# A change to a kernel

A Trainium2 kernel in raw Bass for eight cores. Each change is traced through the code before it is run; then its result is given, and at the end why.

## The reference

~~~python
import jax, jax.numpy as jnp
from jax import lax
import numpy as np
D_MODEL = 1024
BATCH = 8
SEQ = 2048
DEPTH = 1
D_MIX = D_MODEL
RET_WIDTH = D_MIX // 2
POOL_WIDTH = D_MIX - RET_WIDTH
RET_HEADS = 4
RET_HEAD_DIM = RET_WIDTH // RET_HEADS
RET_CHUNK = 128
ROPE_BASE = 10000.0
POOL_WINDOWS = (2, 4, 8, 16)
POOL_GROUPS = len(POOL_WINDOWS)
POOL_GROUP_DIM = POOL_WIDTH // POOL_GROUPS
IN_COLS = 4 * RET_WIDTH + POOL_WIDTH
N_GROUPS = 4
EXPERTS_PER_GROUP = 8
N_EXPERTS = N_GROUPS * EXPERTS_PER_GROUP
TOP_K_INNER = 2
D_EXPERT = 256
ALPHA = (2.0 * DEPTH) ** 0.25
BETA = (8.0 * DEPTH) ** -0.25
LN_EPS = 1e-5
kernel_name = "hymba_retention_pool_hiermoe_deepnorm_adaln"
def _layer_norm(x, w=None, b=None):
    xf = x.astype(jnp.float32)
    mu = jnp.mean(xf, axis=-1, keepdims=True)
    var = jnp.mean(jnp.square(xf - mu), axis=-1, keepdims=True)
    y = (xf - mu) * lax.rsqrt(var + LN_EPS)
    if w is not None:
        y = y * w.astype(jnp.float32) + b.astype(jnp.float32)
    return y.astype(x.dtype)
def _rotary(t, cos, sin):
    t1, t2 = jnp.split(t, 2, axis=-1)
    return jnp.concatenate([t1 * cos - t2 * sin, t1 * sin + t2 * cos], axis=-1)
def _retention(q, k, v):
    B, S, H, Dh = q.shape
    nc = S // RET_CHUNK
    lg = jnp.log1p(-jnp.exp2(-5.0 - jnp.arange(H, dtype=jnp.float32)))
    qc = q.reshape(B, nc, RET_CHUNK, H, Dh)
    kc = k.reshape(B, nc, RET_CHUNK, H, Dh)
    vc = v.reshape(B, nc, RET_CHUNK, H, Dh)
    i = jnp.arange(RET_CHUNK, dtype=jnp.float32)
    rel = i[:, None] - i[None, :]
    dmat = jnp.where(rel[None] >= 0, jnp.exp(jnp.maximum(rel, 0.0)[None] * lg[:, None, None]), 0.0)
    scores = jnp.einsum('bnchd,bnmhd->bnhcm', qc, kc) * dmat[None, None]
    intra = jnp.einsum('bnhcm,bnmhd->bnchd', scores, vc)
    k_decay = jnp.exp((RET_CHUNK - 1.0 - i)[None, :] * lg[:, None])
    kv = jnp.einsum('bnmhd,hm,bnmhe->nbhde', kc, k_decay, vc)
    chunk_decay = jnp.exp(RET_CHUNK * lg)[None, :, None, None]
    def step(state, kv_n):
        return state * chunk_decay + kv_n, state
    _, prev = lax.scan(step, jnp.zeros((B, H, Dh, Dh), jnp.float32), kv)
    q_decay = jnp.exp((i + 1.0)[:, None] * lg[None, :])
    cross = jnp.einsum('bnchd,nbhde,ch->bnche', qc, prev, q_decay)
    return (intra + cross).reshape(B, S, H, Dh)
def _multi_scale_pool(p):
    B, S, _ = p.shape
    pf = p.astype(jnp.float32)
    cs = jnp.concatenate([jnp.zeros((B, 1, POOL_WIDTH), jnp.float32), jnp.cumsum(pf, axis=1)], axis=1)
    t = jnp.arange(S)
    outs = []
    for g, w in enumerate(POOL_WINDOWS):
        lo_c, hi_c = g * POOL_GROUP_DIM, (g + 1) * POOL_GROUP_DIM
        csg = cs[:, :, lo_c:hi_c]
        upper = csg[:, 1:]
        lower = jnp.pad(csg[:, :S - w + 1], ((0, 0), (w - 1, 0), (0, 0)))
        count = jnp.minimum(t + 1, w).astype(jnp.float32)[None, :, None]
        outs.append((upper - lower) / count - pf[:, :, lo_c:hi_c])
    return jnp.stack(outs, axis=2)
def _hier_moe(u, w_group, b_group, w_router, b_router, w1, w3, w2):
    T = u.shape[0]
    gp = jax.nn.softmax((u @ w_group + b_group).astype(jnp.float32), axis=-1)
    g_prob, g_idx = lax.top_k(gp, 1)
    el = (u @ w_router + b_router).astype(jnp.float32).reshape(T, N_GROUPS, EXPERTS_PER_GROUP)
    sel = jnp.take_along_axis(el, g_idx[:, :, None], axis=1)[:, 0]
    top_v, top_i = lax.top_k(sel, TOP_K_INNER)
    cw = g_prob * jax.nn.softmax(top_v, axis=-1)
    within = jnp.einsum('tk,tke->te', cw, jax.nn.one_hot(top_i, EXPERTS_PER_GROUP, dtype=jnp.float32))
    gates = (jax.nn.one_hot(g_idx[:, 0], N_GROUPS, dtype=jnp.float32)[:, :, None] * within[:, None, :]).astype(u.dtype)
    y = jnp.zeros_like(u)
    for grp in range(N_GROUPS):
        h = jax.nn.silu(jnp.einsum('td,edf->tef', u, w1[grp])) * jnp.einsum('td,edf->tef', u, w3[grp])
        h = h * gates[:, grp, :, None]
        y = y + jnp.einsum('tef,efd->td', h, w2[grp])
    return y
def setup_inputs(seed: int = 0) -> dict:
    key = jax.random.key(seed)
    ks = jax.random.split(key, 24)
    D = D_MODEL
    nrm = jax.random.normal
    col_gain = jnp.concatenate([
        jnp.ones((2 * RET_WIDTH,), jnp.float32),
        jnp.full((RET_WIDTH,), BETA, jnp.float32),
        jnp.ones((RET_WIDTH,), jnp.float32),
        jnp.full((POOL_WIDTH,), BETA, jnp.float32),
    ])
    return {
        "x": nrm(ks[0], (BATCH, SEQ, D), jnp.float32),
        "c": nrm(ks[1], (BATCH, D), jnp.float32),
        "positions": jnp.broadcast_to(jnp.arange(SEQ, dtype=jnp.int32), (BATCH, SEQ)),
        "w_ada": nrm(ks[2], (DEPTH, D, 6 * D), jnp.float32) * D ** -0.5,
        "b_ada": 0.02 * nrm(ks[3], (DEPTH, 6 * D), jnp.float32),
        "w_in": nrm(ks[4], (DEPTH, D, IN_COLS), jnp.float32) * D ** -0.5 * col_gain,
        "ret_gn_w": 1.0 + 0.02 * nrm(ks[5], (DEPTH, RET_WIDTH), jnp.float32),
        "w_pool": nrm(ks[6], (DEPTH, POOL_GROUPS, POOL_GROUP_DIM, POOL_GROUP_DIM), jnp.float32) * POOL_GROUP_DIM ** -0.5,
        "pool_scale": 1.0 + 0.02 * nrm(ks[7], (DEPTH, POOL_WIDTH), jnp.float32),
        "w_out": nrm(ks[8], (DEPTH, D_MIX, D), jnp.float32) * D_MIX ** -0.5 * BETA,
        "ln1_w": 1.0 + 0.02 * nrm(ks[9], (DEPTH, D), jnp.float32),
        "ln1_b": 0.02 * nrm(ks[10], (DEPTH, D), jnp.float32),
        "w_group": nrm(ks[11], (DEPTH, D, N_GROUPS), jnp.float32) * D ** -0.5,
        "b_group": 0.01 * nrm(ks[12], (DEPTH, N_GROUPS), jnp.float32),
        "w_router": nrm(ks[13], (DEPTH, D, N_EXPERTS), jnp.float32) * D ** -0.5,
        "b_router": 0.01 * nrm(ks[14], (DEPTH, N_EXPERTS), jnp.float32),
        "w1": nrm(ks[15], (DEPTH, N_GROUPS, EXPERTS_PER_GROUP, D, D_EXPERT), jnp.float32) * D ** -0.5 * BETA,
        "w3": nrm(ks[16], (DEPTH, N_GROUPS, EXPERTS_PER_GROUP, D, D_EXPERT), jnp.float32) * D ** -0.5 * BETA,
        "w2": nrm(ks[17], (DEPTH, N_GROUPS, EXPERTS_PER_GROUP, D_EXPERT, D), jnp.float32) * D_EXPERT ** -0.5 * BETA,
        "ln2_w": 1.0 + 0.02 * nrm(ks[18], (DEPTH, D), jnp.float32),
        "ln2_b": 0.02 * nrm(ks[19], (DEPTH, D), jnp.float32),
    }
def reference(x, c, positions, w_ada, b_ada, w_in, ret_gn_w, w_pool, pool_scale, w_out,
              ln1_w, ln1_b, w_group, b_group, w_router, b_router, w1, w3, w2, ln2_w, ln2_b):
    B, S, D = x.shape
    inv_freq = ROPE_BASE ** (-jnp.arange(0, RET_HEAD_DIM, 2, dtype=jnp.float32) / RET_HEAD_DIM)
    ang = positions.astype(jnp.float32)[..., None] * inv_freq
    cos, sin = jnp.cos(ang)[:, :, None, :], jnp.sin(ang)[:, :, None, :]
    c_act = jax.nn.silu(c)
    for l in range(DEPTH):
        ada = (c_act @ w_ada[l] + b_ada[l])[:, None, :]
        shift1, scale1, gate1, shift2, scale2, gate2 = jnp.split(ada, 6, axis=-1)
        u = _layer_norm(x) * (1.0 + scale1) + shift1
        proj = u @ w_in[l]
        q, k, v, g, p = jnp.split(proj, [RET_WIDTH, 2 * RET_WIDTH, 3 * RET_WIDTH, 4 * RET_WIDTH], axis=-1)
        hs = (B, S, RET_HEADS, RET_HEAD_DIM)
        qr = _rotary(q.reshape(hs).astype(jnp.float32), cos, sin)
        kr = _rotary(k.reshape(hs).astype(jnp.float32), cos, sin) * RET_HEAD_DIM ** -0.5
        r = _retention(qr, kr, v.reshape(hs).astype(jnp.float32))
        r_mu = jnp.mean(r, axis=-1, keepdims=True)
        r_var = jnp.mean(jnp.square(r - r_mu), axis=-1, keepdims=True)
        r = ((r - r_mu) * lax.rsqrt(r_var + LN_EPS)).reshape(B, S, RET_WIDTH) * ret_gn_w[l]
        ret_out = jax.nn.silu(g) * r.astype(x.dtype)
        pooled = _multi_scale_pool(p).astype(x.dtype)
        pool_out = jnp.einsum('bsgc,gcd->bsgd', pooled, w_pool[l]).reshape(B, S, POOL_WIDTH) * pool_scale[l]
        mix = jnp.concatenate([ret_out, pool_out], axis=-1) @ w_out[l]
        x = _layer_norm(ALPHA * x + gate1 * mix, ln1_w[l], ln1_b[l])
        u2 = _layer_norm(x) * (1.0 + scale2) + shift2
        y = _hier_moe(u2.reshape(B * S, D), w_group[l], b_group[l], w_router[l], b_router[l],
                      w1[l], w3[l], w2[l]).reshape(B, S, D)
        x = _layer_norm(ALPHA * x + gate2 * y, ln2_w[l], ln2_b[l])
    return x
~~~

## The kernel

This version passes the check below. Parts that the changes do not touch are left out, as marked.

~~~python
import numpy as np
from contextlib import ExitStack
import concourse.bass as bass
import concourse.mybir as mybir
from concourse.bass_utils import run_bass_kernel_spmd
F32 = mybir.dt.float32
BF16 = mybir.dt.bfloat16
I32 = mybir.dt.int32
ALU = mybir.AluOpType
AF = mybir.ActivationFunctionType
AX = mybir.AxisListType
T = 2048
D = 1024
NT = 16
H = 4
NE = 32
ALPHA = 2.0 ** 0.25
LN_EPS = 1e-5
POOL_WINDOWS = (2, 4, 8, 16)
BIG = 1.0e9
TWO_PI = float(2.0 * np.pi)
CAP = 256
NOV = 15
NU = NE + NOV
NHI = 96
NSLOT = 7
NUG = 4
WORDER = (4, 1, 0, 2, 3)
ENGS = ("pe", "act", "dve", "pool", "sp")
GRAN = 16
DMA_SEMS = {"sp": 24, "pool": 24}
class Prog:
    def __init__(self):
        self.ops = []
        self.bulk = []
        self.reg = {}
        self.state = {}
        self.bounds = []
        self.regs = {}
    def region(self, name, off, n):
        self.reg[name] = (off, n)
    def _keys(self, name):
        r = self.reg.get(name)
        if r is None:
            return (name,)
        return range(r[0] // GRAN, (r[0] + r[1] + GRAN - 1) // GRAN)
    def _add(self, eng, fns, reads, writes, cost, mb, rank):
        if eng in ("act", "dve"):
            pr = [r for r in reads if r.startswith("pb")]
            reads = [r for r in reads if not r.startswith("pb")]
            writes = list(writes) + pr
        i = len(self.ops)
        preds = set()
        for name in reads:
            for k in self._keys(name):
                s = self.state.setdefault(k, [None, []])
                if s[0] is not None:
                    preds.add(s[0])
                s[1].append(i)
        for name in writes:
            for k in self._keys(name):
# ... lines 62 to 66 left out
        preds.discard(i)
        self.ops.append([eng, fns, preds, cost, mb, rank])
        return i
    def op(self, eng, fn, reads=(), writes=(), cost=0.3, rank=0.0):
        fns = fn if isinstance(fn, list) else [fn]
        return self._add(eng, fns, reads, writes, cost, None, rank)
    def dma(self, eng, fn, reads=(), writes=(), mb=0.5, cost=None, rank=0.0, chain=0, after=()):
        c = cost if cost is not None else (0.45 if eng == "sp" else 0.7)
        i = self._add(eng, [fn], reads, writes, c, mb, rank)
        self.ops[i][2].update(after)
        if chain:
            if len(self.bulk) >= chain:
                self.ops[i][2].add(self.bulk[-chain])
            self.bulk.append(i)
        return i
    def schedule(self):
        n = len(self.ops)
        succ = [[] for _ in range(n)]
        left = [0] * n
        for i, o in enumerate(self.ops):
            left[i] = len(o[2])
            for p in o[2]:
                succ[p].append(i)
        lat = {"pe": 0.45, "act": 0.2, "dve": 0.15, "pool": 0.25, "sp": 0.2}
        free = {e: 0.0 for e in ENGS}
        est = [0.0] * n
        ready = {e: [] for e in ENGS}
        for i in range(n):
            if not left[i]:
                ready[self.ops[i][0]].append(i)
        order = []
        self.starts = {}
# ... lines 99 to 136 left out
    def emit(self, nc, stack):
# ... lines 138 to 145 left out
        for i in order:
# ... lines 147 to 168 left out
            if mb is None:
                cnt[eng] += 1
                info[i] = (eng, cnt[eng], dict(sn), len(info))
                streams[eng].append((list(waits.items()), fns, eng))
            else:
                dval[key] = dval.get(key, 0) + 16
                info[i] = (key, dval[key], dict(sn), len(info))
                streams[eng].append((list(waits.items()), fns, key))
        sems = {}
        for e in ENGS:
            sems[e] = stack.enter_context(nc.semaphore("s_" + e))
        for key in dval:
            sems[key] = stack.enter_context(nc.semaphore("d_%s_%d" % (key[1], key[2])))
# ... lines 182 to 204 left out
def _consts():
# ... lines 206 to 220 left out
    amat = np.zeros((128, 3, 4, 128), np.float64)
    for g, w in enumerate(POOL_WINDOWS):
        for t in range(128):
            cnt0 = min(t + 1, w)
# ... lines 225 to 236 left out
    rcst[:, 160:192] = CAP * np.arange(32)[None, :]
    rcst[:, 192:224] = (CAP * (NE - 1) - CAP * np.arange(32))[None, :]
    rcst[:, 224:239] = np.arange(15)[None, :]
    rcst[:, 239] = m
# ... lines 241 to 249 left out
def c_act(n):
    return 0.2 + n * 0.00083
def c_dve(n):
    return 0.16 + n * 0.00105
def build_nc():
    consts, CD = _consts()
    nc = bass.Bass("TRN2", target_bir_lowering=False)
    def din(name, shape, dt=F32):
        return nc.dram_tensor(name, list(shape), dt, kind="ExternalInput").ap()
    x = din("x", [T, D])
    cols = din("cols", [128, 64])
    pos = din("pos", [1, T], I32)
    w_ada = din("w_ada", [128, 12 * 4096])
    w_in = din("w_in", [128, 5 * 4096])
    w_pool = din("w_pool", [128, 512])
    w_out = din("w_out", [128, 8192])
    ln1w = din("ln1w", [1, D]); ln1b = din("ln1b", [1, D])
    ln2w = din("ln2w", [1, D]); ln2b = din("ln2b", [1, D])
    wr = din("wr", [128, 288]); br = din("br", [1, 36])
    w123 = din("w123", [NE * 128, 6144])
    c_rt = din("rcst", [128, 256]); c_tri = din("tri", [128, 128])
    c_ident = din("ident", [128, 128]); c_perm = din("perm", [128, 128])
    c_mask = din("mask", [128, 512]); c_small = din("small", [128, 16]); c_amat = din("amat", [128, 1536])
    out = nc.dram_tensor("out", [T, D], F32, kind="ExternalOutput").ap()
    u2d = nc.dram_tensor("u2d", [T, D], BF16, kind="Internal").ap()
    ytok = nc.dram_tensor("ytok", [2 * T, D], F32, kind="Internal").ap()
    P = Prog()
    P.bounds += [("bw", NE * 128 - 1), ("bt", T - 1), ("by", 2 * T - 1)]
    X, CAT, WO, S0 = 0, 16384, 24576, 28672
    st = ExitStack()
    with st:
        M = st.enter_context(nc.sbuf_tensor("M", [128, 50648], F32))
        RC = st.enter_context(nc.sbuf_tensor("RC", [128, 1536], F32))
        G2 = st.enter_context(nc.sbuf_tensor("G2", [128, 1024], F32))
        pps = [st.enter_context(nc.psum_tensor("pp%d" % i, [128, 1024], F32)) for i in range(4)]
        def pb(i):
            return pps[i // 2][:, (i % 2) * 512:(i % 2 + 1) * 512]
        def pbb(i):
            return pb(i).bitcast(BF16)
        def pp(i):
            return pps[i][:, :]
        def B(names, off, ncol, dt=F32, pat=None, **kw):
            for nm in (names if isinstance(names, (list, tuple)) else [names]):
                P.region(nm, off, ncol)
            v = M[:, off:off + ncol]
            if dt != F32:
                v = v.bitcast(dt)
            if pat:
                v = v.rearrange(pat, **kw)
            return v
        rc_at = [0]
        def C(ncol, dt=F32):
            v = RC[:, rc_at[0]:rc_at[0] + ncol]
            rc_at[0] += ncol
            return v.bitcast(dt) if dt != F32 else v
        def dve(fn, reads, writes, cost, **kw):
            return P.op("dve", fn, reads, writes, cost, **kw)
        def act(fn, reads, writes, cost, **kw):
            return P.op("act", fn, reads, writes, cost, **kw)
        def pe(fns, reads, writes, cost, **kw):
            return P.op("pe", fns, reads, writes, cost, **kw)
        ident = C(128); identb = C(64, BF16); permb = C(64, BF16)
        colsb = C(64)
# ... lines 313 to 316 left out
        br_b = C(36); stat = C(256); gst_all = C(160); adaT = C(128); rcst = C(256); negh = C(4)
        wsl = {}
        for j, blk in enumerate(WORDER):
            wsl[blk] = B("win%d" % blk, X + j * 2048, 2048, BF16, "p (k n) -> p k n", k=8)
        uTb = [B(["uT%d_%d" % (i, k) for k in range(0)], X + 10240 + i * 2048, 2048, BF16, "p (k t) -> p k t", k=8) for i in range(2)]
        for i in range(2):
            for k in range(8):
                P.region("uT%d_%d" % (i, k), X + 10240 + i * 2048 + k * 256, 256)
        xn = [B("xn%d" % i, X + 14336 + i * 512, 512, BF16) for i in range(4)]
        ada = [B("ada%d" % i, (CAT + i * 2048) if i < 4 else (WO + (i - 4) * 2048), 2048, BF16, "p (k n) -> p k n", k=8) for i in range(6)]
        cat = []
        for t in range(NT):
            cat.append(B([], CAT + t * 512, 512, BF16, "p (k t) -> p k t", k=8))
            P.region("catlo%d" % t, CAT + t * 512, 256)
            P.region("cathi%d" % t, CAT + t * 512 + 256, 256)
        catall = M[:, CAT:CAT + 8192].bitcast(BF16).rearrange("p (n k t) -> p n k t", n=16, k=8)
        wout = B("wout", WO, 4096, BF16, "p (k d) -> p k d", k=8)
        for k in range(8):
            P.region("wout%d" % k, WO + k * 512, 512)
        s_ = S0
        cs_all = B([], s_, 2048); sn_all = B([], s_ + 2048, 2048)
        for b in range(4):
# ... lines 339 to 357 left out
        NV = 6
        vt = [B("v%d" % i, s_ + 16128 + i * 256, 256, BF16) for i in range(NV)]
        kt = [B("kt%d" % i, s_ + 17664 + i * 256, 256, BF16) for i in range(2)]
        S = B("S", s_ + 18176, 512)
        prev = [B("prev%d" % i, s_ + 18688 + i * 256, 256, BF16) for i in range(2)]
        maskT = B("maskT", s_ + 19200, 512, F32, "p (h c) -> p h c", h=4)
        sT = [B("sT%d" % i, s_ + 19712 + i * 256, 256, BF16, "p (h c) -> p h c", h=4) for i in range(2)]
        sg = [B("sg%d" % i, s_ + 20224 + i * 256, 256, BF16) for i in range(2)]
        ro = [B("ro%d" % i, s_ + 20736 + i * 256, 256, BF16) for i in range(2)]
        rn = B("rn", s_ + 21248, 512)
        amat0 = B("amat0", s_ + 21248, 512, F32, "p (g t) -> p g t", g=4)
        t_posi = B("posi", s_ + 9472, 512, I32)
        t_rr = B("rr", s_ + 10496, 512); t_nf = B("nf", s_ + 11008, 512)
        gate_b = G2[:, 0:1024]
        def ada_load(j):
            sl = j if j < 4 else 4 + j % 2
            P.dma("pool", lambda e: e.dma_start(out=ada[sl].rearrange("p k n -> p (k n)"), in_=w_ada[:, j * 4096:(j + 1) * 4096]),
                  writes=["ada%d" % sl], mb=2.0, chain=2)
        def win_load(blk):
            j = WORDER.index(blk)
            P.dma("pool", lambda e: e.dma_start(out=wsl[blk].rearrange("p k n -> p (k n)"), in_=w_in[:, j * 4096:(j + 1) * 4096]),
                  writes=["win%d" % blk], mb=2.0, chain=2)
        def x_buf(t):
            return (xie[t], "xie%d" % t) if t < 4 else (xin[t % 2], "xin%d" % (t % 2))
        def x_load(t):
            xb, kx = x_buf(t)
            P.dma("sp", lambda e: e.dma_start(out=xb, in_=x[t * 128:(t + 1) * 128, :]), writes=[kx])
        P.op("pool", lambda e: e.memset(negh, -0.5), [], ["negh"], 0.1)
        P.dma("sp", lambda e: e.dma_start(out=colsb, in_=cols), writes=["colsb"], mb=0.03)
        for j in (0, 2):
            ada_load(j)
        P.dma("sp", lambda e: e.dma_start(out=ident, in_=c_ident), writes=["ident"], mb=0.06)
        P.dma("sp", lambda e: e.dma_start(out=sm, in_=c_small), writes=["sm"], mb=0.01)
        P.op("act", lambda e: e.activation(out=cbf, in_=ccol, func=AF.Silu), ["colsb"], ["cbf"], 1.5)
        dve(lambda e: e.tensor_copy(out=identb, in_=ident), ["ident"], ["identb"], 0.23)
# ... lines 393 to 398 left out
        posi = cs_all.bitcast(I32)
        P.dma("sp", lambda e: e.dma_start(out=posi, in_=pos.partition_broadcast(128)), writes=["cs%d" % b for b in range(4)], mb=1.0)
        for b in range(4):
            bs = slice(b * 512, (b + 1) * 512)
# ... lines 403 to 416 left out
        def ada_chunk(j):
            sl = j if j < 4 else 4 + j % 2
            bank = 6 + j % 2
            c0 = j * 4
            fns = []
            for i in range(4):
                for k in range(8):
                    fns.append(lambda e, i=i, k=k: e.matmul(pb(bank)[:, i:i + 1], lhsT=ada[sl][:, k, i * 128:(i + 1) * 128], rhs=cbf[:, k:k + 1],
                                                           start=(k == 0), stop=(k == 7)))
            pe(fns, ["cbf", "ada%d" % sl], ["pb%d" % bank], 3.6)
            addv = 1.0 if j in (2, 3, 8, 9) else 0.0
            dve(lambda e: e.scalar_tensor_tensor(out=adaCol[:, c0:c0 + 4], in0=pb(bank)[:, 0:4], scalar=addv, in1=bcol[:, c0:c0 + 4], op0=ALU.add, op1=ALU.add),
# ... lines 429 to 432 left out
        def gate_row(j0, dst, key, mul):
            c0 = j0 * 4
            pe([lambda e: e.transpose(out=pb(5)[0:8, 0:128], in_=adaCol[:, c0:c0 + 8], identity=ident)],
               ["adaCol%d" % j0, "adaCol%d" % (j0 + 1), "ident"], ["pb5"], 0.3)
            dve(lambda e: e.tensor_copy(out=adaT[0:8, :], in_=pb(5)[0:8, 0:128]), ["pb5"], ["adaT"], 0.3)
            for hh in range(2):
                pe([lambda e, hh=hh, i=i: e.matmul(pb(6 + hh)[:, i * 128:(i + 1) * 128],
                                                   lhsT=ident[0:8, hh * 4 + i:hh * 4 + i + 1].to_broadcast([8, 128]),
                                                   rhs=adaT[0:8, :], start=True, stop=True) for i in range(4)],
                   ["adaT", "ident"], ["pb%d" % (6 + hh)], 1.6)
            act(lambda e: e.activation(out=dst, in_=pp(3), func=AF.Copy, scale=mul), ["pb6", "pb7"], [key], c_act(1024))
        def ln_tail(col0, key, eps, two=False):
            s1, s2, nm, rs = [stat[:, col0 + i:col0 + i + 1] for i in range(4)]
            dve(lambda e: e.tensor_scalar(out=nm, in0=s1, scalar1=-1.0 / 1024.0, scalar2=None, op0=ALU.mult), [key + "s1"], [key + "nm"], 0.13)
            dve(lambda e: e.scalar_tensor_tensor(out=rs, in0=s1, scalar=nm, in1=s2, op0=ALU.mult, op1=ALU.add), [key + "s1", key + "nm", key + "s2"], [key + "rs"], 0.15)
            dve(lambda e: e.tensor_scalar(out=rs, in0=rs, scalar1=1024.0 * eps, scalar2=None, op0=ALU.add), [key + "rs"], [key + "rs"], 0.13)
            P.op("pool", lambda e: e.tensor_tensor(out=rs, in0=rs, in1=negh[:, 0:1], op=ALU.pow), [key + "rs", "negh"], [key + "rs"], 0.65)
            return nm, rs
        def a1_tile(t):
            i = t % 4
            xb, kx = x_buf(t)
            if t >= 4:
                x_load(t)
            c0 = (t % 16) * 4
            key = "A%d" % t
            act(lambda e: e.activation(out=xn[i], in_=xb, func=AF.Square, accum_out=stat[:, c0 + 1:c0 + 2]), [kx], ["xn%d" % i, key + "s2"], 1.25)
            act(lambda e: e.activation(out=xn[i], in_=xb, func=AF.Copy, accum_out=stat[:, c0:c0 + 1]), [kx], ["xn%d" % i, key + "s1"], 1.25)
            nm, rs = ln_tail(c0, key, LN_EPS)
            dve(lambda e: e.tensor_scalar(out=xn[i], in0=xb, scalar1=nm, scalar2=rs, op0=ALU.add, op1=ALU.mult), [kx, key + "nm", key + "rs"], ["xn%d" % i], 0.81)
        def a1_block(b):
            u = uTb[b % 2]
            for j in range(4):
                bank = j % 2
                pe([lambda e, i=i, kk=kk, j=j, bank=bank: e.transpose(out=pbb(bank)[:, kk * 512 + i * 128:kk * 512 + (i + 1) * 128],
                                                      in_=xn[i][:, (2 * j + kk) * 128:(2 * j + kk + 1) * 128], identity=identb)
                    for i in range(4) for kk in range(2)],
                   ["xn%d" % i for i in range(4)] + ["identb"], ["pb%d" % bank], 0.95)
                for kk in range(2):
                    kc = 2 * j + kk
                    act(lambda e, kc=kc, kk=kk, bank=bank: e.activation(out=u[:, kc, :], in_=pbb(bank)[:, kk * 512:(kk + 1) * 512], func=AF.Identity,
                                                                        scale=adaCol[:, 8 + kc:9 + kc], bias=adaCol[:, kc:kc + 1]),
                        ["pb%d" % bank] + ["adaCol%d" % c for c in (kc // 4, 2 + kc // 4)], ["uT%d_%d" % (b % 2, kc)], 0.78)
        prc = [0]
        def pr_bank():
            prc[0] += 1
            return 2 + prc[0] % 2
        def tok_proj(t, blk):
            b = t // 4
            u = uTb[b % 2]
            bank = pr_bank()
            is_ = slice((t % 4) * 128, (t % 4 + 1) * 128)
            pe([lambda e, kc=kc: e.matmul(pb(bank), lhsT=u[:, kc, is_], rhs=wsl[blk][:, kc, :], start=(kc == 0), stop=(kc == 7)) for kc in range(8)],
               ["uT%d_%d" % (b % 2, kc) for kc in range(8)] + ["win%d" % blk], ["pb%d" % bank], 1.8)
            return bank
        def p_tile(t):
            bank = tok_proj(t, 4)
            pc = ptok[t % 2]
            pq = ptok[(t - 1) % 2]
            act(lambda e: e.activation(out=pc, in_=pb(bank), func=AF.Copy), ["pb%d" % bank], ["ptok%d" % (t % 2)], 0.62)
            fns = []
            for g in range(4):
                gs = slice(g * 128, (g + 1) * 128)
                rhs = amat0[:, g, :] if t == 0 else amat[:, 0, g, :]
                fns.append(lambda e, gs=gs, rhs=rhs: e.matmul(pb(4)[:, gs], lhsT=pc[:, gs], rhs=rhs, start=True, stop=(t == 0)))
                if t > 0:
                    fns.append(lambda e, gs=gs, g=g: e.matmul(pb(4)[:, gs], lhsT=pq[:, gs], rhs=amat[:, 1, g, :], start=False, stop=True))
            rd = ["ptok%d" % (t % 2)] + (["amat0"] if t == 0 else ["amat", "ptok%d" % ((t - 1) % 2)])
            pe(fns, rd, ["pb4"], 2.0)
            act(lambda e: e.activation(out=pooled[:, t % 4], in_=pb(4).rearrange("p (g t) -> p g t", g=4), func=AF.Copy), ["pb4"], ["pooled%d" % (t % 4)], 0.62)
        def v_tile(t):
            bank = tok_proj(t, 2)
            act(lambda e: e.activation(out=vt[t % NV], in_=pb(bank), func=AF.Copy), ["pb%d" % bank], ["v%d" % (t % NV)], 0.62)
        def pool_block(b):
            for g in range(4):
                pe([lambda e, g=g: e.matmul(pb(4), lhsT=wpool[:, g, :], rhs=pooled[:, :, g, :], start=True, stop=True)],
                   ["wpool"] + ["pooled%d" % i for i in range(4)], ["pb4"], 0.25)
                act(lambda e, g=g: e.activation(out=catall[:, b * 4:(b + 1) * 4, 4 + g, :], in_=pb(4).rearrange("p (n t) -> p n t", n=4),
                                                func=AF.Identity, scale=psc[:, g:g + 1]),
                    ["pb4", "colsb"], ["cathi%d" % (b * 4 + i) for i in range(4)], 0.7)
        ru = [0]
        def rot(b, which, h):
            u = uTb[b % 2]
            bank = pr_bank()
            hs = slice(h * 128, (h + 1) * 128)
            c = ru[0] % 2
            ru[0] += 1
            bs = slice(b * 512, (b + 1) * 512)
            pe([lambda e, kc=kc: e.matmul(pb(bank), lhsT=wsl[which][:, kc, hs], rhs=u[:, kc, :], start=(kc == 0), stop=(kc == 7)) for kc in range(8)],
               ["uT%d_%d" % (b % 2, kc) for kc in range(8)] + ["win%d" % which], ["pb%d" % bank], 1.8)
            act(lambda e: e.activation(out=qb[c], in_=pb(bank), func=AF.Copy), ["pb%d" % bank], ["qb%d" % c], 0.62)
            pe([lambda e: e.matmul(pb(4), lhsT=permb, rhs=qb[c], start=True, stop=True)], ["permb", "qb%d" % c], ["pb4"], 0.25)
            dve(lambda e: e.tensor_tensor(out=rt1[c], in0=pb(bank), in1=cs_all[:, bs], op=ALU.mult), ["pb%d" % bank, "cs%d" % b], ["rt1%d" % c], 0.69)
            dve(lambda e: e.tensor_tensor(out=rt2[c], in0=pb(4), in1=sn_all[:, bs], op=ALU.mult), ["pb4", "sn%d" % b], ["rt2%d" % c], 0.69)
            dst = (qT if which == 0 else krT)[b % 2]
            P.op("pool", lambda e: e.tensor_tensor(out=dst[:, h, :], in0=rt1[c], in1=rt2[c], op=ALU.add), ["rt1%d" % c, "rt2%d" % c],
                 ["%s%d_%d" % ("qk"[which], b % 2, h)], 1.27)
        rb = [0]
        def r_bank():
            rb[0] += 1
            return 5 + rb[0] % 2
        def ret_a(t):
            b = t // 4
            is_ = slice((t % 4) * 128, (t % 4 + 1) * 128)
            kr, qr = krT[b % 2], qT[b % 2]
            kk = ["k%d_%d" % (b % 2, h) for h in range(4)]
            kq = ["q%d_%d" % (b % 2, h) for h in range(4)]
            v = vt[t % NV]
            kv = "v%d" % (t % NV)
            hsl = [slice(h * 128, (h + 1) * 128) for h in range(4)]
            act(lambda e: e.activation(out=prev[t % 2], in_=S, func=AF.Copy), ["S"], ["prev%d" % (t % 2)], 0.63)
            b1 = r_bank()
            pe([lambda e, h=h: e.matmul(pb(b1)[:, hsl[h]], lhsT=kr[:, h, is_], rhs=qr[:, h, is_], start=True, stop=True) for h in range(4)],
               kk + kq, ["pb%d" % b1], 0.5)
            dve(lambda e: e.tensor_tensor(out=sT[t % 2], in0=pb(b1).rearrange("p (h c) -> p h c", h=4), in1=maskT, op=ALU.mult),
                ["pb%d" % b1, "maskT"], ["sT%d" % (t % 2)], 0.69)
            if t < NT - 1:
                b0 = r_bank()
                pe([lambda e, h=h: e.transpose(out=pbb(b0)[:, hsl[h]], in_=kr[:, h, is_], identity=identb) for h in range(4)],
                   kk + ["identb"], ["pb%d" % b0], 0.5)
                dve(lambda e: e.tensor_tensor(out=kt[t % 2].rearrange("p (h d) -> p h d", h=4), in0=pbb(b0)[:, 0:512].rearrange("p (h d) -> p h d", h=4),
                                              in1=vdec.unsqueeze(2).to_broadcast([128, 4, 128]), op=ALU.mult),
                    ["pb%d" % b0, "sm"], ["kt%d" % (t % 2)], 0.69)
                b2 = r_bank()
                pe([lambda e, h=h: e.matmul(pb(b2)[:, hsl[h]], lhsT=kt[t % 2][:, hsl[h]], rhs=v[:, hsl[h]], start=True, stop=True) for h in range(4)],
                   ["kt%d" % (t % 2), kv], ["pb%d" % b2], 0.5)
                for h in range(4):
                    dve(lambda e, h=h: e.scalar_tensor_tensor(out=S[:, hsl[h]], in0=S[:, hsl[h]], scalar=CD[h], in1=pb(b2)[:, hsl[h]], op0=ALU.mult, op1=ALU.add),
                        ["pb%d" % b2], ["S"], 0.29)
            bg = tok_proj(t, 3)
            act(lambda e: e.activation(out=sg[t % 2], in_=pb(bg), func=AF.Silu), ["pb%d" % bg], ["sg%d" % (t % 2)], 0.62)
            fns = []
            for h in range(4):
                fns.append(lambda e, h=h: e.matmul(pb(7)[:, hsl[h]], lhsT=sT[t % 2][:, h, :], rhs=v[:, hsl[h]], start=True, stop=False))
                fns.append(lambda e, h=h: e.matmul(pb(7)[:, hsl[h]], lhsT=qr[:, h, is_], rhs=prev[t % 2][:, hsl[h]], start=False, stop=True))
            pe(fns, ["sT%d" % (t % 2), kv, "prev%d" % (t % 2)] + kq, ["pb7"], 0.95)
            g0 = (t % 4) * 40
            gs_, gm, gr = gst_all[:, g0:g0 + 24], gst_all[:, g0 + 24:g0 + 32], gst_all[:, g0 + 32:g0 + 36]
            gk = "gs%d" % (t % 4)
            for h in range(4):
                dve(lambda e, h=h: e.bn_stats(out=gs_[:, h * 6:(h + 1) * 6], in_=pb(7)[:, hsl[h]]), ["pb7"], [gk + "s%d" % h], 0.29)
            for h in range(4):
                dve(lambda e, h=h: e.bn_aggr(out=gm[:, h * 2:(h + 1) * 2], in_=gs_[:, h * 6:(h + 1) * 6]), [gk + "s%d" % h], [gk + "m%d" % h], 0.18)
            gms = [gk + "m%d" % h for h in range(4)]
            dve(lambda e: e.tensor_tensor(out=gr, in0=gm.rearrange("p (h two) -> p h two", two=2)[:, :, 1], in1=epsq, op=ALU.add), gms + ["sm"], [gk + "r"], 0.15)
            P.op("pool", lambda e: e.tensor_tensor(out=gr, in0=gr, in1=negh, op=ALU.pow), [gk + "r", "negh"], [gk + "r"], 1.0)
            for h in range(4):
                dve(lambda e, h=h: e.tensor_scalar(out=rn[:, hsl[h]], in0=pb(7)[:, hsl[h]], scalar1=gm[:, 2 * h:2 * h + 1], scalar2=gr[:, h:h + 1],
                                                   op0=ALU.subtract, op1=ALU.mult), ["pb7", gk + "r"] + gms, ["rn"], 0.29)
            dve(lambda e: e.tensor_tensor(out=ro[t % 2], in0=rn, in1=sg[t % 2], op=ALU.mult), ["rn", "sg%d" % (t % 2)], ["ro%d" % (t % 2)], 0.69)
        def ret_b(t):
            hsl = [slice(h * 128, (h + 1) * 128) for h in range(4)]
            b3 = r_bank()
            pe([lambda e, h=h: e.transpose(out=pbb(b3)[:, hsl[h]], in_=ro[t % 2][:, hsl[h]], identity=identb) for h in range(4)],
               ["ro%d" % (t % 2), "identb"], ["pb%d" % b3], 0.5)
            act(lambda e: e.activation(out=cat[t][:, 0:4, :], in_=pbb(b3)[:, 0:512].rearrange("p (h t) -> p h t", h=4), func=AF.Copy),
                ["pb%d" % b3], ["catlo%d" % t], 0.62)
# ... lines 589 to 592 left out
        late = [P.bulk[2]]
        P.dma("pool", lambda e: e.dma_start(out=permb, in_=c_perm), writes=["permb"], mb=0.06)
        P.dma("pool", lambda e: e.dma_start(out=wpool.rearrange("p g d -> p (g d)"), in_=w_pool), writes=["wpool"], mb=0.25, after=late)
        P.dma("sp", lambda e: e.dma_start(out=amat0, in_=c_amat[:, 0:512]), writes=["amat0"], mb=0.25, after=late)
        P.dma("sp", lambda e: e.dma_start(out=amat.rearrange("p k g t -> p (k g t)"), in_=c_amat[:, 512:1536]), writes=["amat"], mb=0.5, after=late)
        a1_block(0)
        win_load(1)
        win_load(0)
        win_load(2)
        win_load(3)
        lastw = [P.bulk[-2]]
        P.dma("sp", lambda e: e.dma_start(out=maskT.rearrange("p h c -> p (h c)"), in_=c_mask), writes=["maskT"], mb=0.25, after=[early])
        P.op("pool", lambda e: e.memset(S, 0.0), [], ["S"], 0.5)
        ada_load(4)
        ada_load(5)
        for b in range(4):
            for i in range(4):
                t = b * 4 + i
                p_tile(t)
                rot(b, 1, i)
                rot(b, 0, i)
                if b < 3:
                    a1_tile(t + 4)
                if t % 2 == 1 and t < 16:
                    j = 4 + t // 2
                    ada_chunk(j)
                    if j + 2 < 12:
                        ada_load(j + 2)
                if b > 0:
                    v_tile(t - 4)
                    ret_a(t - 4)
                    if t - 5 >= 0:
                        ret_b(t - 5)
            pool_block(b)
            if b < 3:
                a1_block(b + 1)
        acc = [B("acc%d" % t, X + t * 1024, 1024) for t in range(NT)]
        xin2 = [B("xin2%d" % i, S0 + i * 1024, 1024) for i in range(2)]
        xn2 = [B("xn2%d" % i, S0 + 2048 + i * 1024, 1024) for i in range(2)]
        u2f = [B("u2f%d" % i, S0 + 4096 + i * 1024, 1024, F32, "p (k t) -> p k t", k=8) for i in range(2)]
        ln1w_b = B("ln1w", S0 + 6144, 1024); ln1b_b = B("ln1b", S0 + 7168, 1024)
        sc2_b = B("sc2b", S0 + 8192, 1024); sh2_b = B("sh2b", S0 + 9216, 1024)
        junk = B("junk", S0 + 10240, 512, BF16)
        lgt_all = B([], S0 + 10752, 576, F32, "p (n c) -> p n c", n=16)
        for t in range(NT):
            P.region("lgt%d" % t, S0 + 10752 + t * 36, 36)
        P.region("lgt", S0 + 10752, 576)
        def a5_head():
            P.dma("pool", lambda e: e.dma_start(out=wout.rearrange("p k d -> p (k d)"), in_=w_out), writes=["wout"], mb=4.2)
            gate_row(4, gate_b, "gate_b", 1.0)
            for k in range(8):
                if k < 4:
                    dve(lambda e, k=k: e.scalar_tensor_tensor(out=wout[:, k, :], in0=wout[:, k, :], scalar=gnc[:, k:k + 1], in1=gate_b, op0=ALU.mult, op1=ALU.mult),
                        ["gate_b", "colsb"], ["wout%d" % k], 1.2)
                else:
                    dve(lambda e, k=k: e.tensor_tensor(out=wout[:, k, :], in0=wout[:, k, :], in1=gate_b, op=ALU.mult), ["gate_b"], ["wout%d" % k], 1.2)
            P.dma("sp", lambda e: e.dma_start(out=ln1w_b, in_=ln1w.partition_broadcast(128)), writes=["ln1w"], after=lastw)
            P.dma("sp", lambda e: e.dma_start(out=ln1b_b, in_=ln1b.partition_broadcast(128)), writes=["ln1b"], after=lastw)
            act(lambda e: e.activation(out=ln1w_b, in_=ln1w_b, func=AF.Copy, scale=32.0), ["ln1w"], ["ln1w"], c_act(1024))
            gate_row(8, sc2_b, "sc2b", 1.0)
            gate_row(6, sh2_b, "sh2b", 1.0)
            gate_row(10, gate_b, "gate_b", 1.0 / ALPHA)
            P.dma("sp", lambda e: e.dma_start(out=rcst, in_=c_rt), writes=["rcst"], mb=0.13, after=lastw)
            P.dma("sp", lambda e: e.dma_start(out=wr_sb.rearrange("p k n -> p (k n)"), in_=wr), writes=["wr"], mb=0.15, after=lastw)
            P.dma("sp", lambda e: e.dma_start(out=br_b, in_=br.partition_broadcast(128)), writes=["brb"], mb=0.02, after=lastw)
        def a5(t):
            i = t % 2
            xb = xin2[i]
            at = acc[t]
            ka = "acc%d" % t
            P.dma("sp", lambda e: e.dma_start(out=xb, in_=x[t * 128:(t + 1) * 128, :]), writes=["xin2%d" % i])
            mp = 3 if (t >= 8 and t % 2) else 0
            mk = ["pb%d" % (2 * mp), "pb%d" % (2 * mp + 1)]
            for hh in range(2):
                pe([lambda e, kc=kc, hh=hh: e.matmul(pb(2 * mp + hh), lhsT=cat[t][:, kc, :], rhs=wout[:, kc, hh * 512:(hh + 1) * 512],
                                                     start=(kc == 0), stop=(kc == 7)) for kc in range(8)],
                   ["catlo%d" % t, "cathi%d" % t, "wout"], [mk[hh]], 1.8)
            c1, c2 = 64 + t * 4, 128 + t * 4
            k1, k2 = "L%d" % t, "M%d" % t
            dve(lambda e: e.scalar_tensor_tensor(out=at, in0=xb, scalar=ALPHA, in1=pp(mp), op0=ALU.mult, op1=ALU.add, accum_out=stat[:, c1:c1 + 1]),
                ["xin2%d" % i] + mk, [ka, k1 + "s1"], 1.32)
            act(lambda e: e.activation(out=junk, in_=at, func=AF.Square, accum_out=stat[:, c1 + 1:c1 + 2]), [ka], ["junk", k1 + "s2"], 1.25)
            nm, rs = ln_tail(c1, k1, LN_EPS)
            dve(lambda e: e.scalar_tensor_tensor(out=at, in0=at, scalar=nm, in1=ln1w_b, op0=ALU.add, op1=ALU.mult), ["ln1w", k1 + "nm"], [ka], 1.24)
            dve(lambda e: e.scalar_tensor_tensor(out=at, in0=at, scalar=rs, in1=ln1b_b, op0=ALU.mult, op1=ALU.add, accum_out=stat[:, c2:c2 + 1]),
                ["ln1b", k1 + "rs"], [ka, k2 + "s1"], 1.32)
            act(lambda e: e.activation(out=junk, in_=at, func=AF.Square, accum_out=stat[:, c2 + 1:c2 + 2]), [ka], ["junk", k2 + "s2"], 1.25)
            nm2, rs2 = ln_tail(c2, k2, LN_EPS)
            xq = xn2[i]
            kx = "xn2%d" % i
            dve(lambda e: e.scalar_tensor_tensor(out=xq, in0=at, scalar=nm2, in1=sc2_b, op0=ALU.add, op1=ALU.mult), [ka, "sc2b", k2 + "nm"], [kx], 1.24)
            dve(lambda e: e.scalar_tensor_tensor(out=xq, in0=xq, scalar=rs2, in1=sh2_b, op0=ALU.mult, op1=ALU.add), ["sh2b", k2 + "rs"], [kx], 1.24)
            P.dma("pool", lambda e: e.dma_start(out=u2d[t * 128:(t + 1) * 128, :], in_=xq), reads=[kx], writes=["u2d%d" % t], mb=0.5)
            for hf in range(2):
                pe([lambda e, kc=kc: e.transpose(out=pb(2 + kc // 4)[:, (kc % 4) * 128:(kc % 4 + 1) * 128], in_=xq[:, kc * 128:(kc + 1) * 128], identity=ident)
                    for kc in range(hf * 4, hf * 4 + 4)], [kx, "ident"], ["pb%d" % (2 + hf)], 0.8)
            act(lambda e: e.activation(out=u2f[i].rearrange("p k t -> p (k t)"), in_=pp(1), func=AF.Copy), ["pb2", "pb3"], ["u2f%d" % i], c_act(1024))
            pe([lambda e, kc=kc: e.matmul(pb(4)[:, 0:36], lhsT=u2f[i][:, kc, :], rhs=wr_sb[:, kc, :], start=(kc == 0), stop=(kc == 7)) for kc in range(8)],
               ["u2f%d" % i, "wr"], ["pb4"], 2.6)
            dve(lambda e: e.tensor_tensor(out=lgt_all[:, t, :], in0=pb(4)[:, 0:36], in1=br_b, op=ALU.add), ["pb4", "brb"], ["lgt%d" % t], 0.19)
        wbase = [S0 + 12080, S0 + 15152, S0 + 18224, CAT, CAT + 3072, CAT + 6144, CAT + 9216]
        wflat = [B("w%d" % i, o, 3072, BF16) for i, o in enumerate(wbase)]
        w1s = [M[:, o:o + 1024].bitcast(BF16).rearrange("p (k f) -> p k f", k=8) for o in wbase]
        w3s = [M[:, o + 1024:o + 2048].bitcast(BF16).rearrange("p (k f) -> p k f", k=8) for o in wbase]
        w2s = [M[:, o + 2048:o + 3072].bitcast(BF16).rearrange("p (c d) -> p c d", c=2) for o in wbase]
        ug = [B("ug%d" % i, S0 + i * 512, 512, BF16) for i in range(2 * NUG)]
        IX = S0 + 4096
        gidx = B("gidx", IX, 96, I32); sidx = B("sidx", IX + 96, 96, I32); gslot = B("gslot", IX + 192, 96); widx = B("widx", IX + 288, 16, I32)
        uTg = [B([], S0 + 4400 + i * 1024, 1024, BF16, "p (k t) -> p k t", k=8) for i in range(2)]
        for i in range(2):
            for a in range(2):
                P.region("uTg%d%d" % (i, a), S0 + 4400 + i * 1024 + a * 512, 512)
        hT = [B("hT%d" % i, S0 + 6448 + i * 256, 256, BF16, "p (c t) -> p c t", c=2) for i in range(2)]
        s_t = [B("s_t%d" % i, S0 + 6960 + i * 512, 512) for i in range(2)]
        yst = [B("yst%d" % i, S0 + 7984 + i * 1024, 1024) for i in range(4)]
        seq = list(range(6))
        rest = list(range(6, NE))
        ov = list(range(NE, NU))
        while rest or ov:
            if ov:
                seq.append(ov.pop(0))
            seq += rest[:2]
            rest = rest[2:]
        def load_w(s):
            if s >= NU:
                return
            u = seq[s]
            sl = s % NSLOT
            if u < NE:
                P.dma("pool", lambda e: e.dma_start(out=wflat[sl], in_=w123[u * 128:(u + 1) * 128, :]), writes=["w%d" % sl], mb=3.1)
            else:
                P.dma("pool", lambda e: e.indirect_dma_start(
                    out=wflat[sl], out_offset=None, in_=w123, in_offset=bass.IndirectOffsetOnAxis(ap=widx[:, u - NE:u - NE + 1], axis=0),
                    bounds_check=P.regs["bw"], oob_is_err=False), reads=["widx"], writes=["w%d" % sl], mb=0.6, cost=1.05)
        a5_head()
        for i in range(4):
            v_tile(12 + i)
            ret_a(12 + i)
            ret_b(11 + i)
            a5(2 * i)
            a5(2 * i + 1)
        ret_b(15)
        for s in range(3):
            load_w(s)
        for t in range(8, NT):
            a5(t)
            if t == 9:
                load_w(3)
            if t == 14:
                load_w(4)
        load_w(5)
        Q = S0 + 4400
# ... lines 745 to 748 left out
        SC = CAT + 9216
# ... lines 750 to 752 left out
        def sb_(off, ncol, dt=F32):
            v = M[:, Q + off:Q + off + ncol]
            return v.bitcast(dt) if dt != F32 else v
# ... lines 756 to 768 left out
        io15 = rcst[:, 224:239]; pcol = rcst[:, 239:240]; thr7 = rcst[:, 240:247]; ep1 = rcst[:, 1:33]
        P.dma("sp", lambda e: e.dma_start(out=trif, in_=c_tri), writes=["trif"], mb=0.06)
        dve(lambda e: e.memset(onesb, 1.0), [], ["onesb"], 0.1)
        dve(lambda e: e.tensor_copy(out=trib, in_=trif), ["trif"], ["trib"], 0.23)
        L4 = lgt_all[:, :, 32:36]
        g3 = lambda ap_: ap_.rearrange("p (n c) -> p n c", n=16)
        bc = lambda ap_, c: ap_.unsqueeze(2).to_broadcast([128, 16, c])
        def dv(fn, reads=(), cost=0.16, writes=("rB",)):
            dve(fn, ["rB"] + list(reads), list(writes), cost)
        def dm(fn, reads=(), cost=0.16):
            dve(fn, ["rM"] + list(reads), ["rM"], cost)
        def dw(fn, reads=(), cost=0.6):
            dve(fn, ["rW"] + list(reads), ["rW"], cost)
        for i in range(2):
            dm(lambda e, i=i: e.memset(cpad[i], 0.0))
# ... lines 784 to 819 left out
        for k, mk in enumerate((m1, m2)):
# ... lines 821 to 872 left out
        def gather(s):
            if s >= NU:
                return
            u = seq[s]
            for tt in range(2):
                b_ = (s % NUG) * 2 + tt
                col = u * 2 + tt
                P.dma("pool", lambda e, b_=b_, col=col: e.indirect_dma_start(
                    out=ug[b_], out_offset=None, in_=u2d, in_offset=bass.IndirectOffsetOnAxis(ap=gidx[:, col:col + 1], axis=0),
                    bounds_check=P.regs["bt"], oob_is_err=False),
                    reads=["gidx"] + ["u2d%d" % n for n in range(NT)], writes=["ug%d" % b_], mb=0.15, cost=1.05)
# ... lines 884 to 899 left out
        def stage1(s):
            sl = s % NSLOT
            pr = s % 2
            d_ = uTg[pr]
            for a, ws in enumerate((w1s, w3s)):
                pe([lambda e, ws=ws, k=k, fc=fc, a=a: e.matmul(pb(2 + a)[:, fc * 256:(fc + 1) * 256], lhsT=ws[sl][:, k, fc * 128:(fc + 1) * 128],
                                                          rhs=d_[:, k, :], start=(k == 0), stop=(k == 7)) for fc in range(2) for k in range(8)],
                   ["w%d" % sl, "uTg%d0" % pr, "uTg%d1" % pr], ["pb%d" % (2 + a)], 2.1)
            act(lambda e: e.activation(out=s_t[pr], in_=pb(2), func=AF.Silu), ["pb2"], ["s_t%d" % pr], 0.62)
            dve(lambda e: e.tensor_tensor(out=hT[pr].rearrange("p c t -> p (c t)"), in0=pb(3), in1=s_t[pr], op=ALU.mult), ["pb3", "s_t%d" % pr], ["hT%d" % pr], 0.69)
# ... lines 910 to 969 left out
_CACHE = {}
def kernel(x, c, positions, w_ada, b_ada, w_in, ret_gn_w, w_pool, pool_scale, w_out,
           ln1_w, ln1_b, w_group, b_group, w_router, b_router, w1, w3, w2, ln2_w, ln2_b):
    if "nc" not in _CACHE:
# ... lines 974 to 978 left out
    def rows(w, n):
        return f(w).reshape(8, 128, n, 512).transpose(1, 2, 0, 3)
    win = rows(w_in[0], 5)[:, list(WORDER)]
    shared = dict(
        w_ada=f(rows(w_ada[0], 12)).reshape(128, 12 * 4096), w_in=f(win).reshape(128, 5 * 4096),
# ... lines 984 to 988 left out
        w123=f(np.concatenate([
            np.asarray(w1[0]).reshape(NE, 8, 128, 256).transpose(0, 2, 1, 3).reshape(NE * 128, 2048),
            np.asarray(w3[0]).reshape(NE, 8, 128, 256).transpose(0, 2, 1, 3).reshape(NE * 128, 2048),
            np.asarray(w2[0]).reshape(NE, 2, 128, D).transpose(0, 2, 1, 3).reshape(NE * 128, 2048)], axis=1)),
# ... lines 993 to 1007 left out
~~~

## The check

Each version is built for the chip and then run in the instruction-level simulator with its race detector on. The run must end, and the outputs must be finite and agree with the reference within bounds. A version can fail by a data race, a semaphore race, a deadlock, NaN or inf, wrong values, a read of memory that it has not written, or a refusal by the build. The simulator fills memory that was never written with NaN and refuses most reads of bytes that still belong to an earlier tile.

## Change 1, to the kernel above

~~~diff
--- before.py
+++ after.py
@@ -24,6 +24,7 @@
 NU = NE + NOV
 NHI = 96
 NSLOT = 7
+STAGED = [u for u in range(6, NE) if u % 3]
 NUG = 4
 WORDER = (4, 1, 0, 2, 3)
 ENGS = ("pe", "act", "dve", "pool", "sp")
@@ -33,6 +34,7 @@
     def __init__(self):
         self.ops = []
         self.bulk = []
+        self.stg = []
         self.reg = {}
         self.state = {}
         self.bounds = []
@@ -272,6 +274,7 @@
     c_mask = din("mask", [128, 512]); c_small = din("small", [128, 16]); c_amat = din("amat", [128, 1536])
     out = nc.dram_tensor("out", [T, D], F32, kind="ExternalOutput").ap()
     u2d = nc.dram_tensor("u2d", [T, D], BF16, kind="Internal").ap()
+    wbf = nc.dram_tensor("wbf", [len(STAGED) * 128, 6144], BF16, kind="Internal").ap()
     ytok = nc.dram_tensor("ytok", [2 * T, D], F32, kind="Internal").ap()
     P = Prog()
     P.bounds += [("bw", NE * 128 - 1), ("bt", T - 1), ("by", 2 * T - 1)]
@@ -371,11 +374,11 @@
         gate_b = G2[:, 0:1024]
         def ada_load(j):
             sl = j if j < 4 else 4 + j % 2
-            P.dma("pool", lambda e: e.dma_start(out=ada[sl].rearrange("p k n -> p (k n)"), in_=w_ada[:, j * 4096:(j + 1) * 4096]),
+            P.dma("pool", lambda e: e.dma_start(out=ada[sl].rearrange("p k n -> p (k n)"), in_=w_ada[:, j * 4096:(j + 1) * 4096], max_dma_last_dim=1024),
                   writes=["ada%d" % sl], mb=2.0, chain=2)
         def win_load(blk):
             j = WORDER.index(blk)
-            P.dma("pool", lambda e: e.dma_start(out=wsl[blk].rearrange("p k n -> p (k n)"), in_=w_in[:, j * 4096:(j + 1) * 4096]),
+            P.dma("pool", lambda e: e.dma_start(out=wsl[blk].rearrange("p k n -> p (k n)"), in_=w_in[:, j * 4096:(j + 1) * 4096], max_dma_last_dim=1024),
                   writes=["win%d" % blk], mb=2.0, chain=2)
         def x_buf(t):
             return (xie[t], "xie%d" % t) if t < 4 else (xin[t % 2], "xin%d" % (t % 2))
@@ -605,10 +608,22 @@
         P.op("pool", lambda e: e.memset(S, 0.0), [], ["S"], 0.5)
         ada_load(4)
         ada_load(5)
+        gate = [0]
+        def stage_w(after):
+            i = len(P.stg)
+            if i >= len(STAGED):
+                return
+            u = STAGED[i]
+            P.stg.append(P.dma("pool", lambda e: e.dma_start(out=wbf[i * 128:(i + 1) * 128, :], in_=w123[u * 128:(u + 1) * 128, :], max_dma_last_dim=1024), writes=["wb%d" % u], mb=4.2, after=after))
+            if i:
+                P.ops[P.stg[-1]][2].add(P.stg[-2])
         for b in range(4):
             for i in range(4):
                 t = b * 4 + i
+                if t >= 4:
+                    stage_w([gate[0]])
                 p_tile(t)
+                gate[0] = len(P.ops) - 1
                 rot(b, 1, i)
                 rot(b, 0, i)
                 if b < 3:
@@ -627,7 +642,7 @@
             if b < 3:
                 a1_block(b + 1)
         acc = [B("acc%d" % t, X + t * 1024, 1024) for t in range(NT)]
-        xin2 = [B("xin2%d" % i, S0 + i * 1024, 1024) for i in range(2)]
+        xin2 = [B("xin2%d" % i, o, 1024) for i, o in enumerate((S0, S0 + 1024, X + 14336, X + 15360))]
         xn2 = [B("xn2%d" % i, S0 + 2048 + i * 1024, 1024) for i in range(2)]
         u2f = [B("u2f%d" % i, S0 + 4096 + i * 1024, 1024, F32, "p (k t) -> p k t", k=8) for i in range(2)]
         ln1w_b = B("ln1w", S0 + 6144, 1024); ln1b_b = B("ln1b", S0 + 7168, 1024)
@@ -657,10 +672,10 @@
             P.dma("sp", lambda e: e.dma_start(out=br_b, in_=br.partition_broadcast(128)), writes=["brb"], mb=0.02, after=lastw)
         def a5(t):
             i = t % 2
-            xb = xin2[i]
+            xb = xin2[t % 4]
             at = acc[t]
             ka = "acc%d" % t
-            P.dma("sp", lambda e: e.dma_start(out=xb, in_=x[t * 128:(t + 1) * 128, :]), writes=["xin2%d" % i])
+            P.dma("sp", lambda e: e.dma_start(out=xb, in_=x[t * 128:(t + 1) * 128, :]), writes=["xin2%d" % (t % 4)])
             mp = 3 if (t >= 8 and t % 2) else 0
             mk = ["pb%d" % (2 * mp), "pb%d" % (2 * mp + 1)]
             for hh in range(2):
@@ -670,7 +685,7 @@
             c1, c2 = 64 + t * 4, 128 + t * 4
             k1, k2 = "L%d" % t, "M%d" % t
             dve(lambda e: e.scalar_tensor_tensor(out=at, in0=xb, scalar=ALPHA, in1=pp(mp), op0=ALU.mult, op1=ALU.add, accum_out=stat[:, c1:c1 + 1]),
-                ["xin2%d" % i] + mk, [ka, k1 + "s1"], 1.32)
+                ["xin2%d" % (t % 4)] + mk, [ka, k1 + "s1"], 1.32)
             act(lambda e: e.activation(out=junk, in_=at, func=AF.Square, accum_out=stat[:, c1 + 1:c1 + 2]), [ka], ["junk", k1 + "s2"], 1.25)
             nm, rs = ln_tail(c1, k1, LN_EPS)
             dve(lambda e: e.scalar_tensor_tensor(out=at, in0=at, scalar=nm, in1=ln1w_b, op0=ALU.add, op1=ALU.mult), ["ln1w", k1 + "nm"], [ka], 1.24)
@@ -718,15 +733,20 @@
                 return
             u = seq[s]
             sl = s % NSLOT
-            if u < NE:
-                P.dma("pool", lambda e: e.dma_start(out=wflat[sl], in_=w123[u * 128:(u + 1) * 128, :]), writes=["w%d" % sl], mb=3.1)
+            if u in STAGED:
+                i = STAGED.index(u)
+                P.dma("sp", lambda e: e.dma_start(out=wflat[sl], in_=wbf[i * 128:(i + 1) * 128, :]), reads=["wb%d" % u], writes=["w%d" % sl], mb=1.6)
+            elif u < NE:
+                P.dma("pool", lambda e: e.dma_start(out=wflat[sl], in_=w123[u * 128:(u + 1) * 128, :], max_dma_last_dim=1024), writes=["w%d" % sl], mb=3.1)
             else:
                 P.dma("pool", lambda e: e.indirect_dma_start(
                     out=wflat[sl], out_offset=None, in_=w123, in_offset=bass.IndirectOffsetOnAxis(ap=widx[:, u - NE:u - NE + 1], axis=0),
                     bounds_check=P.regs["bw"], oob_is_err=False), reads=["widx"], writes=["w%d" % sl], mb=0.6, cost=1.05)
         a5_head()
         for i in range(4):
+            stage_w([gate[0]])
             v_tile(12 + i)
+            gate[0] = len(P.ops) - 1
             ret_a(12 + i)
             ret_b(11 + i)
             a5(2 * i)
~~~

### Trace

1. The diff, hunk by hunk.
   - `STAGED = [u for u in range(6, NE) if u % 3]` is a new list of expert numbers.
   - `self.stg` is a list of staging op indices.
   - `wbf` is a new Internal BF16 DRAM tensor with `len(STAGED) * 128` rows of 6144.
   - `ada_load`, `win_load` and the direct `load_w` path gain `max_dma_last_dim=1024`.
   - `stage_w(after)` issues a pool DMA from `w123` to `wbf`. It is called in the main loop and in the four-trip tail loop, gated by `gate[0]`.
   - `xin2` grows from two buffers to four; the new ones are at `X + 14336` and `X + 15360`. `a5` indexes them by `t % 4`.
   - `load_w` reads `wbf` on the sp queue for staged experts.

2. The new `xin2` buffers. `acc[t]` lies at `X + t * 1024`, so `xin2[2]` is exactly `acc14` (14·1024 = 14336) and `xin2[3]` is exactly `acc15`. Could a load overwrite a finished accumulator? The users of `xin2[2]` are t = 2, 6, 10, 14, and of `xin2[3]` t = 3, 7, 11, 15. `acc14` is first written in a5(14), after the last load of `xin2[2]`, and `acc15` likewise in a5(15). No a5 with t above 15 exists. Closed by `for t in range(8, NT)`.

3. In a5(14) the first dve op has `out=at` and `in0=xb` on the same bytes. It is an elementwise op with identical start and step, so each element is read before its own write. The other operand is `pp(mp)` in PSUM, and it is the only tensor input from PSUM. The op's read key and write key share granules; `preds.discard(i)` removes the edge to itself. The order from load to op comes from the granules of `xin22`, which the load writes and the op reads; `acc14` shares them, since `_keys` maps both names to `range(r[0] // GRAN, ...)`.

4. Earlier tenants of X+14336..16384 are `xn0`..`xn3`, four tiles of 512 columns. Their last reads are the transposes of `a1_block(3)`, issued at the end of trip b = 2. The first load into `xin2[2]` belongs to a5(2), issued later, and its write meets the xn granules in `state`. The edges for a write fall in partly left out lines of `_add`, which treat every region alike. `uTb[1]` ends at X+14336, so the later `tok_proj` reads do not overlap.

5. Operand legality of the staging path. `stage_w` casts F32 to BF16 between two DRAM tensors on the pool queue; the Trainium skill's DMA page ties a cast during DMA to SWDGE, which this is. The sp load in `load_w` copies BF16 to BF16 into `wflat[sl]`, so it needs no cast and is legal on HWDGE. Shapes are 128 × 6144 on both sides; `wflat` has 3072 F32 columns viewed as BF16, which is 6144. Whether the builder accepts `max_dma_last_dim` is not shown in the printed lines; the Trainium skill does not say. A split at 1024 turns a 6144 row into 6 pieces, 768 pieces per DMA, far below any per-engine descriptor limit.

6. Order of write and read of `wbf`. The staging DMA has `writes=["wb%d" % u]` and the load has `reads=["wb%d" % u]`. Neither name is a region, so `_keys` returns the name itself, and `s[0]` becomes a predecessor of the load when a writer exists. Staging op n also takes `P.stg[-2]` as predecessor, always an earlier index. `gate[0]` holds `len(P.ops) - 1` after `p_tile` or `v_tile`; at t = 4 it is the last op of p_tile(3). All edges point backwards, so they form no cycle.

7. Does every staged expert get a writer? `STAGED` is 6..31 without multiples of 3. The range has 26 numbers, of which 6, 9, 12, 15, 18, 21, 24, 27, 30 are multiples, nine in all. That leaves 17: 7, 8, 10, 11, 13, 14, 16, 17, 19, 20, 22, 23, 25, 26, 28, 29, 31.

8. Calls of `stage_w`. In the main loop, `if t >= 4: stage_w([gate[0]])` runs for t = 4..15, which is 12 calls. In the tail, `for i in range(4): stage_w([gate[0]])` gives 4. The sum is 16. Each call stages one expert, `u = STAGED[i]` with `i = len(P.stg)`: the first takes index 0 (u = 7), the twelfth index 11 (u = 23), the last index 15 (u = 29). The guard `if i >= len(STAGED): return` is never met, because i stops at 15.

9. Is there a seventeenth call in an unprinted line? The last hunk ends inside the tail loop, and no other line is added. The name `stage_w` is new, so no unchanged line calls it. Index 16, u = 31, has no staging DMA, and `wbf` rows 2048..2175 have no writer; nothing else names `wbf` as `out`.

10. Is u = 31 loaded from `wbf`? `seq` begins with 0..5, then each of the first thirteen trips of the while loop appends one overflow unit and two of `rest`. The thirteenth trip appends 44, 30, 31, so u = 31 sits at s = 6 + 38 = 44, below `NU` = 47. `load_w(44)` takes `u in STAGED`, sets i = 16 and reads `wbf[2048:2176, :]` into `w2` (44 % 7 = 2). The printed calls cover s = 0..5; the later calls are in left-out lines, but every unit in `seq` needs its weights and u = 31 is an ordinary expert, so its load is part of the passing flow. The read key `"wb31"` has state `[None, []]`, so the load does not even wait.

11. Consequence. The DMA fetches DRAM bytes that no instruction wrote, on every schedule. The simulator fills such memory with NaN. If the read were let through, `stage1(44)` would feed these weights to the matmuls and NaN would follow in `pb2` and `pb3`. The never-written read comes first.

12. Weighing. The `xin2` aliasing, the cast and the ordering keys close by steps 2 to 6. The count of 17 staged experts against 16 staging calls does not close, and it is independent of schedule and data. The forecast is a read of never-written `wbf` rows for expert 31; the nearest alternative label is the NaN that this read carries into the matmuls.

Verdict before the run: it reads memory that it has not written, or goes out of bounds (chance of passing: 4 in 100).

### Result

The version produced NaN or inf.

~~~text
NonfiniteError: wbf has 786432 nan elements, 100%
~~~

## Trying a fix

Steps 8 to 10 found it: the message's 786432 elements are 128 × 6144, one expert's slice of `wbf`, and 100% NaN fits rows 2048..2175 of expert 31. A seventeenth staging call is needed; placed after the tail loop, it keeps the existing gates.

~~~diff
--- before.py
+++ after.py
@@ -753,4 +753,5 @@
             a5(2 * i + 1)
         ret_b(15)
+        stage_w([gate[0]])
         for s in range(3):
             load_w(s)
~~~

The added call takes index 16, so expert 31 gets `wb31` as a write key, recorded before `load_w(44)` reads it; the load then waits for that DMA. Calls and `STAGED` both count 17. Its predecessors are earlier ops, so no cycle arises. The load at s = 44 refills `w2` late, so the other staged loads had likely run already. What remains is a fault in the last units or the final values. Chance of passing: 88 in 100.

The patched version passed the check.

The run confirms that the added call cures the fault; the patched version was not run on a chip. Besides the staging chain and the gate, the patch adds the wait of expert 31's load for its staging DMA, and the whole change is kept. Lowering `if t >= 4:` to 3 would supply the call too (not run). "had likely run already" in the forecast rests on left-out `load_w` calls. The aliasing and the DMA splits were not tested alone.

## Why change 1 failed

The rule is that of the code: a staged expert's weights must be written to `wbf` before `load_w` reads them, and the checker refuses a source holding NaN. Before the change `load_w` read the input `w123`, which needs no producer in the kernel. A key without a writer gives the load no predecessor through that key, so nothing makes it wait for the missing data. A chip would be harmed too (not run): expert 31 would compute with whatever those DRAM bytes held.

The trace in hindsight. Steps 7 to 10 decided it, and the result agrees with step 11 in place and cause. Step 12 and the verdict chose the wrong label: the check reported the NaN that fills the unwritten rows, found in `wbf` itself, as NaN or inf, while step 12 expected that label only from NaN carried into the matmuls. Step 4 rested on the left-out write edges of `_add`, step 5 left `max_dma_last_dim` open, and step 10 rested on left-out later `load_w` calls; the result settles that such a load runs. Step 10's "does not even wait" holds for `wb31` only: the load also has `w2` as a write key, which orders it after that slot's earlier users through the left-out write edges. The patched version keeps the `xin2` aliasing, the cast and `max_dma_last_dim`, so those doubts close for the build and the simulator only.

To carry over. When a change splits a list between a producer called once per loop trip and a consumer that tests membership, count the producer's calls against the list's length; an early-return guard hides surplus calls, not missing ones.
